# A change to a kernel

A Trainium2 kernel in Tile. Each change is traced through the code before it is run; then its result is given, and at the end why.

## The inputs

From the reference program:

~~~python
D_MODEL = 1024
BATCH = 1
SEQ = 512
DEPTH = 1
CHUNK = 64
CONV_CH = D_MODEL
CONV_WIDTH = 31
SG_WIDTH = D_MODEL
SG_HEADS = 8
SG_HEAD_DIM = SG_WIDTH // SG_HEADS
SG_BLOCK = 128
N_GROUPS = 4
EXPERTS_PER_GROUP = 8
N_EXPERTS = N_GROUPS * EXPERTS_PER_GROUP
TOP_K = 2
D_EXPERT = D_MODEL // 2
EXPERT_BLOCK = 256
IN_COLS = 2 * CONV_CH + 2 * SG_WIDTH + 2 * D_MODEL
EPS = 1e-6
DEPTH_2 = 2
N_META = 16
MIX_WIDTH = D_MODEL
ATTN_WIDTH = MIX_WIDTH // 2
CONV_WIDTH_2 = MIX_WIDTH - ATTN_WIDTH
HEAD_DIM = 64
N_Q_HEADS = ATTN_WIDTH // HEAD_DIM
N_KV_HEADS = 2
GROUP = N_Q_HEADS // N_KV_HEADS
KV_WIDTH = N_KV_HEADS * HEAD_DIM
CONV_GROUPS = 8
CONV_K = 3
WINDOW = 128
BLOCK = 128
LEAD_PAD = BLOCK - N_META
ROPE_THETA = 500000.0
ROT_DIM = HEAD_DIM // 4
D_FF = 4 * D_MODEL
IN_WIDTH = ATTN_WIDTH + 2 * KV_WIDTH + 3 * CONV_WIDTH_2
_drawn_inputs = setup_inputs
def setup_inputs(seed=0):
    out = dict(first_inputs(seed))
    for name, value in second_inputs(seed + 1).items():
        if name != "x":
            out[name + "_2"] = value
    return out
def setup_inputs(seed=0):
    import zlib
    import numpy as np
    out = dict(_drawn_inputs(seed))
    spreads = {}
    factors = {'sg_ln_g': 8.712,
     'b_sg': 18.482,
     'b_router_group': 50.854,
     'b_router_expert': 31.675,
     'sinks_2': 8.0,
     'conv_b': 3.312,
     'conv_ln_g': 5.864,
     'conv_ln_b': 6.898,
     'b_conv_out': 2.813,
     'sg_ln_b': 23.046,
     'b_sg_out': 3.339,
     'b_out': 3.79,
     'norm_ffn_g': 5.009}
    for name, (base, spread) in spreads.items():
        noise = np.random.default_rng([zlib.crc32(name.encode()), seed]).standard_normal(out[name].shape)
        drawn = base * np.exp(spread * noise) if base else spread * noise
        out[name] = __import__('jax').numpy.asarray(drawn.astype(out[name].dtype))
    for name, factor in factors.items():
        out[name] = (out[name] * factor).astype(out[name].dtype)
    return out
~~~

## The kernel

This version passes the check below. Parts that the changes do not touch are left out, as marked.

~~~python
from collections import deque
from contextlib import ExitStack
import numpy as np
import concourse.bacc as _bacc
import concourse.bass as bass
import concourse.tile as tile
from concourse import mybir
from concourse.bass import ds
from concourse.bass_utils import run_bass_kernel_spmd
F32 = mybir.dt.float32
F32R = mybir.dt.float32r
BF16 = mybir.dt.bfloat16
# ... lines 13 to 16 left out
PSUM = bass.MemoryType.PSUM
D = 1024
KC = 8
T = 512
NT = 4
EPS = 1e-6
TAPS = 31
UNIT = 1024
NE = 32
# ... lines 26 to 31 stand in the diff
        for name, w in spec:
            self.at[name] = (n, w)
            n += w
        self.n = n
# ... lines 36 to 42 stand in the diff
    ("g4", 4), ("e8", 8), ("sort", 32), ("cap", 32), ("off", 1), ("pid", 1), ("p64", 1),
])
C2 = Cols([("pre", 8), ("post", 8), ("mpre", 8), ("mpost", 8), ("ag", 4), ("cg", 4), ("cw", 12)])
class Stream:
    def __init__(self, nc, raw, parts, ahead):
        self.nc, self.raw, self.parts, self.ahead = nc, raw, parts, ahead
        self.todo, self.ready, self.split = deque(), deque(), 0
    def plan(self, *sources):
        self.todo.extend((s, True) for s in sources)
    def plan_raw(self, *sources):
        self.todo.extend((s, False) for s in sources)
    def _emit(self):
        nc = self.nc
        src, cut = self.todo.popleft()
        src = src() if callable(src) else src
        w = self.raw.tile([128, UNIT], F32, tag="raw", name="raw")
        nc.sync.dma_start(w, src)
        if not cut:
            self.ready.append((w, None))
            return
        hi = self.parts.tile([128, UNIT], F32R, tag="whi", name="whi")
        lo = self.parts.tile([128, UNIT], F32R, tag="wlo", name="wlo")
        nc.scalar.activation(hi, w, AF.Copy)
# ... lines 66 to 71 stand in the diff
        if u[1] is not None:
            self.split -= 1
        return u
    def prefetch(self, n):
        while self.todo and (not self.ready or self.split < n and len(self.ready) - self.split < 6):
            self._emit()
class Kernel:
    def __init__(self, tc, a, dbg=None):
        self.tc, self.nc, self.a, self.dbg = tc, tc.nc, a, dbg or {}
        self.bg = deque()
    def run_bg(self, n):
        while n > 0 and self.bg:
            n -= self.bg.popleft()()
    def split(self, hi, lo, src):
        self.nc.scalar.activation(hi, src, AF.Copy)
        self.nc.vector.tensor_tensor(lo, src, hi.bitcast(F32), op=ALU.subtract)
    def mm3(self, out, whi, wlo, xhi, xlo, first, last):
        mm = self.nc.tensor.matmul
        mm(out, whi, xhi, start=first, stop=False)
        mm(out, whi, xlo, start=False, stop=False)
        mm(out, wlo, xhi, start=False, stop=last)
    def dense(self, ps, x, w=None):
        hi, lo = w or self.ws.get()
        for k in range(KC):
            s = slice(k * 128, (k + 1) * 128)
            self.mm3(ps, hi[:, s], lo[:, s], x[k][0], x[k][1], k == 0, k == KC - 1)
    def mm3x(self, out, shi, slo, whi, wlo, first, last):
        mm = self.nc.tensor.matmul
        mm(out, shi, whi, start=first, stop=False)
        mm(out, shi, wlo, start=False, stop=False)
        mm(out, slo, whi, start=False, stop=last)
    def rstd_cols(self, ps, r, tiles, acc, mean):
        nc = self.nc
        for i, (o, n) in enumerate(tiles):
            nc.tensor.matmul(ps[:n, i:i + 1], acc[:, o:o + n], mean, start=True, stop=True)
        for s in self.runs(tiles):
            n = tiles[s.start][1]
            nc.scalar.activation(r[:n, s], ps[:n, s], AF.Sqrt, bias=self.eps[:n])
            nc.vector.reciprocal(r[:n, s], r[:n, s])
    @staticmethod
    def runs(tiles):
        s = 0
        while s < len(tiles):
            e = s
            while e < len(tiles) and tiles[e][1] == tiles[s][1]:
                e += 1
            yield slice(s, e)
            s = e
    def diag(self, out, r, tiles):
        for i, (o, n) in enumerate(tiles):
            self.nc.vector.tensor_scalar(out[:n, o:o + n], self.ident[:n, :n], r[:n, i:i + 1], None, op0=ALU.mult)
    def bcast(self, ps, r, diag, tiles):
        self.diag(diag, r, tiles)
        self.nc.tensor.matmul(ps, self.ones, diag, start=True, stop=True)
# ... lines 126 to 132 stand in the diff
        self.mean = pool.tile([128, 128], F32, name="mean")
        nc.vector.memset(self.mean, 1.0 / D)
        self.eps = pool.tile([128, 1], F32, name="eps")
        nc.vector.memset(self.eps, EPS)
# ... lines 137 to 147 stand in the diff
    def col(self, name, i):
        o, _ = C1.at[name]
        return self.c1[:, o + i:o + i + 1]
    TT = [(i * 128, 128) for i in range(NT)]
    def chunk(self, name, dt=F32):
        return self.ck.tile([128, T], dt, tag="ck", bufs=39, name=name)
    def bank(self, name, shape=(128, T)):
# ... lines 155 to 367 stand in the diff
        wr = rp.tile([128, KC, 4 + NE], F32, name="wr")
        nc.sync.dma_start(wr, self.a["wr"])
        x = []
        for c in range(KC):
            x.append(self.chunk("x0"))
            nc.sync.dma_start(x[c], self.a["xT"][c])
        acc, hg = self.chunk("acc"), [None] * KC
        tok = rt.tile([128, NT, D], F32, name="tok")
        pl = [self.bank("pl") for _ in range(NT)]
        def tokens(c):
# ... lines 378 to 380 left out
            p = self.bank("pt")
# ... lines 382 to 384 left out
        for c in range(KC):
# ... lines 386 to 389 left out
            nc.vector.tensor_scalar(hg[c], x1[c], self.col("g_ffn", c), None, op0=ALU.mult)
            if c == 0:
                nc.scalar.activation(acc, x1[c], AF.Square)
            else:
                sq = self.chunk("sq")
# ... lines 395 to 398 left out
                nc.scalar.activation(rp.tile([128, 1], F32, name="warm"), self.eps, AF.Sqrt)
        tokens(KC - 1)
        return acc, tok, pl
    def warm(self, n):
        p = self.bank("warm")
        for _ in range(n):
            self.nc.tensor.matmul(p.rearrange("p (a b) -> p a b", a=4), self.ones_b,
                                  self.ones_b[:, None, :].to_broadcast([128, 4, 128]), start=True, stop=True)
    def router(self, acc, tok, pl, rp):
        nc, a = self.nc, self.a
        V, tt = nc.vector, nc.vector.tensor_tensor
# ... lines 410 to 413 left out
        def first(name, vals, m, iota, n):
# ... lines 415 to 425 left out
        nc.sync.dma_start(br, bass.AP(tensor=a["br"].tensor, offset=a["br"].offset, ap=[[0, 128], [1, n]]))
        pr, r = self.bank("pr"), new("r", NT)
        self.rstd_cols(pr, r, self.TT, acc, self.mean[:, :1])
        L = new("L", NT, n)
        for t in range(NT):
            V.scalar_tensor_tensor(L[:, t], pl[t][:, :n], r[:, t:t + 1], br, op0=ALU.mult, op1=ALU.add)
        hh, hl = [[None] * 2 for _ in range(NT)], [[None] * 2 for _ in range(NT)]
# ... lines 433 to 436 left out
        self.hh, self.hl = hh, hl
# ... lines 438 to 442 left out
        gl, el = L[:, :, 0:4], L[:, :, 4:n].rearrange("p t (g e) -> p t g e", g=4)
        gm = new("gm", NT)
        V.tensor_reduce(gm, gl, op=ALU.max, axis=AX.X)
# ... lines 446 to 449 left out
        tt(m4, el, og[:, :, :, None].to_broadcast([128, NT, 4, 8]), op=ALU.mult)
# ... lines 451 to 453 left out
        V.tensor_reduce(v1, e8, op=ALU.max, axis=AX.X)
        o1 = first("e1", e8, v1, self.cst("e8"), 8)
        V.scalar_tensor_tensor(e8, o1, -3.0e38, e8, op0=ALU.mult, op1=ALU.add)
        V.tensor_reduce(v2, e8, op=ALU.max, axis=AX.X)
        o2 = first("e2", e8, v2, self.cst("e8"), 8)
        A = []
        for i, o in enumerate((o1, o2)):
            A.append(new(f"A{i}", NT, 4, 8))
            tt(A[i], og[:, :, :, None].to_broadcast([128, NT, 4, 8]), o[:, :, None, :].to_broadcast([128, NT, 4, 8]),
               op=ALU.mult)
        A = [t.rearrange("p t g e -> p t (g e)") for t in A]
# ... lines 465 to 470 stand in the diff
            o = pk[:, t * NE:(t + 1) * NE]
            for s in range(t):
                nc.tensor.matmul(o, self.ones_b, Ab[:, s], start=s == 0, stop=False)
            nc.tensor.matmul(o, self.tri_b, Ab[:, t], start=t == 0, stop=True)
        pn = self.bank("pn")
# ... lines 476 to 550 left out
        def keys_rows(i):
            pb, kb = self.bank("pb"), self.chunk("keyb")
# ... lines 553 to 572 left out
        def begin():
            self.xg, self.onehot = {}, {}
            self.setup(0)
            self.warm(8)
            lower(0)
            lower(1)
            self.gather(0, 0, 1, 2, 3)
            order()
            weights()
            self.gather(0, 4, 5)
            self.gather(0, 6, 7)
# ... lines 584 to 597 left out
    def steps(groups):
        out, due = [], None
        for g, blocks in enumerate(groups):
            for b, ps in enumerate(blocks):
# ... lines 602 to 605 left out
                due = ("down", g, b, 0)
        return out + [due]
    def expert_units(self):
        we, nc = self.a["we"], self.nc
        state = {}
        def src(p, j):
            def get():
                if p < NSTAT:
                    return we[p, j]
                if p not in state:
                    state[p] = nc.sync.value_load(self.eoi[0:1, p:p + 1], min_val=0, max_val=NE - 1)
                return we[ds(state[p], 1), j].rearrange("o p n -> (o p) n")
# ... lines 618 to 624 left out
    def setup(self, g):
        blocks, table = self.groups[g], self.rwp if g else self.rw
        nb = len(blocks)
        P = []
# ... lines 629 to 639 left out
        self.xg[g] = [[self.chunk("xg", F32R) for _ in range(4)] for _ in blocks]
        self.onehot[g] = P
    def gather(self, g, *cs):
        blocks, P = self.groups[g], self.onehot[g]
        n = 128 * len(blocks)
        pg = [self.bank("pg") for _ in cs]
        for s, src in enumerate((self.hh, self.hl)):
# ... lines 647 to 656 left out
    def experts(self, x1, rp, rest):
        nc, ws = self.nc, self.ws
        V, mm = nc.vector, nc.tensor.matmul
        groups, xg, onehot = self.groups, self.xg, self.onehot
# ... lines 661 to 746 left out
        class Spread:
            def __init__(self):
                self.pieces, self.left, self.credit = deque(), 1, 0.0
            def put(self, pieces, slots, wait):
                self.pieces.extend(pieces)
                self.left, self.credit, self.wait = slots, 0.0, wait
# ... lines 753 to 767 left out
        def later(batch):
            if batch:
                combines.run(99)
                combines.put([lambda c=c: combine(batch, c) for c in range(KC)], 32, 4)
        rest = deque(rest)
        batch, prev = [], None
        steps = self.steps(groups)
# ... lines 775 to 812 left out
        V, mm = nc.vector, nc.tensor.matmul
        tt, ts, stt = V.tensor_tensor, V.tensor_scalar, V.scalar_tensor_tensor
# ... lines 815 to 898 left out
    MID = 272
# ... lines 900 to 903 left out
        return self.p2.tile([128, 2, 512], F32, tag="mm", bufs=3, name=name)
    def b2(self, name):
        return self.p2.tile([128, 512], F32, tag="b", bufs=2, name=name)
# ... lines 907 to 917 left out
    def products(self, units, outs, x, hook=None, order=range(KC)):
        mm = self.nc.tensor.matmul
        for n, k in enumerate(order):
            if hook:
                hook(n)
            s = slice(k * 128, (k + 1) * 128)
            for (hi, lo), parts in zip(units, outs):
                for i, (w, xi) in enumerate(((hi, 0), (hi, 1), (lo, 0))):
                    for o, cols in parts:
                        mm(o, w[:, s], x[k][xi][:, cols], start=n == 0 and i == 0, stop=n == KC - 1 and i == 2)
# ... lines 928 to 933 left out
        u, ps = self.ws.get(), self.pair("p")
# ... lines 935 to 949 left out
        us, ps = [self.ws.get(2) for _ in range(3)], [self.pair("p") for _ in range(3)]
# ... lines 951 to 971 left out
        us, ps = [self.ws.get(2 - i) for i in range(3)], [self.pair("p") for _ in range(3)]
# ... lines 973 to 992 left out
        def __init__(self, k, mean, meta, cols=None):
            self.k, self.mean, self.meta, self.cols = k, mean, meta, cols
            self.acc = [k.c2.tile([128, k.MID], F32, tag="acc", bufs=4, name="acc") for _ in range(2)]
# ... lines 996 to 1008 left out
            sq = k.c2.tile([128, k.MID], F32, tag="sq", bufs=2, name="sq")
# ... lines 1010 to 1016 left out
            pr, r = k.b2("pr"), k.c2.tile([128, 4], F32, tag="r", bufs=6, name="r")
# ... lines 1018 to 1031 left out
        def diag(self, hf, r, tiles):
            k, nc = self.k, self.k.nc
            self.d[hf] = d = k.c2.tile([128, k.MID], F32, tag="d", bufs=2, name="d")
            for i, (o, n) in enumerate(tiles):
                o -= hf * k.MID
                nc.vector.tensor_scalar(d[:n, o:o + n], k.ident[:n, :n], r[:n, i:i + 1], None, op0=ALU.mult)
# ... lines 1038 to 1051 left out
                t = k.c2.tile([128, 4], F32, tag="pw", bufs=4, name="pw")
# ... lines 1053 to 1063 left out
                t = [k.c2.tile([128, 4], F32, tag="pw", bufs=4, name="pw") for _ in range(2)]
# ... lines 1065 to 1073 left out
        o, _ = C2.at[name]
# ... lines 1075 to 1082 left out
    def block2(self, h, out):
        nc, a = self.nc, self.a
        V = nc.vector
        tt, ts, stt = V.tensor_tensor, V.tensor_scalar, V.scalar_tensor_tensor
# ... lines 1087 to 1091 left out
        mean = self.mean[:, :1]
# ... lines 1093 to 1107 left out
        sx, sg = self.chunk2("sx"), self.chunk2("sg")
# ... lines 1109 to 1130 left out
        us, ps = [self.ws.get(2 - i) for i in range(3)], [self.pair("p") for _ in range(3)]
        self.products(us, [self.parts(p, True) for p in ps], aa, first)
        squares(KC - 1)
        early = []
# ... lines 1135 to 1144 left out
            pr, r = self.b2("pr"), self.c2.tile([128, 3, 5], F32, name="rf")
# ... lines 1146 to 1171 left out
        for l in range(2):
# ... lines 1173 to 1285 left out
            def tile(t):
                u = Tile()
                u.nq, u.q0 = 128, NM + t * 128
                u.k0 = 0 if t == 0 else u.q0 - 128
                u.ncol = 144 if t == 0 else 256
                u.m0 = 256 - u.ncol
                own = vtok[:, t * 128:t * 128 + 128]
                if t == 0:
                    u.blocks = [(0, NM, vmeta), (NM, 128, own)]
                else:
                    u.blocks = [(0, 128, vtok[:, t * 128 - 128:t * 128]), (128, 128, own)]
                return u
# ... lines 1298 to 1377 left out
            def gated(i, hf, p, c):
                tt(yB[i + 1][:, c], p, yB[i + 1][:, c], op=ALU.mult)
                cb.add(hf, yB[i + 1][:, c])
                if (hf, i) == (0, 1):
                    ca.stats(1)
                if (hf, i) == (1, 0):
                    ca.spread(1)
                    attn_outs(1)
            def conv_out(hf):
                c = self.half(meta, hf)
                def weighted(n):
                    f = yB[n - 4][:, c]
                    if hf == 0:
                        ys[n] = self.hl2("y")
                    stt(f, f, col("cg", n - 4), cb.pb[hf], op0=ALU.mult, op1=ALU.mult)
                    act(ys[n][0][:, c], f, AF.Copy)
                def lower(n):
                    tt(ys[n][1][:, c], yB[n - 4][:, c], ys[n][0][:, c].bitcast(F32), op=ALU.subtract)
                return range(4, KC), weighted, lower
# ... lines 1397 to 1411 left out
            def added(o, chain, gain, dst, pre):
                def make(hf):
                    cols = self.half(meta, hf)
                    def normed(c):
                        stt(o[c][:, cols], o[c][:, cols], col(gain, c), chain.pb[hf], op0=ALU.mult, op1=ALU.mult)
# ... lines 1417 to 1428 left out
            sq, hid, ff = Chain(mean, meta), [], []
            early = []
# ... lines 1431 to 1434 left out
            pw = None
            for qt in range(4):
# ... lines 1437 to 1445 left out
                for c in range(len(hid), KC):
                    p, view = self.dense2(am, meta)
                    t, hl = self.chunk2("t"), self.hl2("h")
# ... lines 1449 to 1453 left out
                for c in range(KC if qt < 3 else 5):
# ... lines 1455 to 1463 left out
                    if qt == 2 and c == 0:
                        pw = sq.powers()
# ... lines 1466 to 1473 left out
            if last:
                def put(make):
                    def out_(hf):
                        order, normed, plus = make(hf)
# ... lines 1478 to 1488 left out
            else:
                aa, early = [None] * KC, []
# ... lines 1491 to 1500 left out
def units_dense(w):
    k, m = w.shape
    return w.reshape(k // 128, 128, m // 128, 128).transpose(2, 1, 0, 3).reshape(m // 128, 128, k)
# ... lines 1504 to 1507 left out
def interleave(a, b):
    k, m = a.shape
    return np.stack([a.reshape(k, m // 128, 128), b.reshape(k, m // 128, 128)], axis=2).reshape(k, 2 * m)
# ... lines 1511 to 1527 left out
def shape_consts():
    p, rows = np.arange(128), lambda v: np.broadcast_to(np.asarray(v), (128, len(v)))
    e = np.arange(NE)
    v = {
# ... lines 1532 to 1536 left out
        "cap": rows(np.where((e >= NSTAT) & (e < NSTAT + NHEAVY), 128, 64)),
        "off": np.where((p >= 32) & (p < 64), 32, 0)[:, None], "pid": p[:, None], "p64": p[:, None] % 64 + KEY * (p[:, None] // 64),
    }
    return np.concatenate([v[n] for n in CS.at], axis=1).astype(np.float32)
def pack(i):
    f = lambda n: np.asarray(i[n], dtype=np.float32)
    w_in, b_in = f("w_in")[0], f("b_in")[0]
    blocks = [w_in[:, j * D:(j + 1) * D] for j in range(6)]
    bb = [b_in[j * D:(j + 1) * D] for j in range(6)]
    cols = lambda v: v.reshape(-1, 128).T
    o = {}
    o["xT"] = np.ascontiguousarray(f("x")[0].T.reshape(KC, 128, T))
    o["cs"] = shape_consts()
    vals = {
        "g_mix": cols(f("norm_mix_g")[0]), "b_a1": cols(bb[0]), "b_a2": cols(bb[1]), "b_u": cols(bb[2]),
        "b_ga": cols(bb[4]), "b_gb": cols(bb[5]), "conv_b": cols(f("conv_b")[0]),
# ... lines 1553 to 1568 stand in the diff
    o["br"] = np.concatenate([f("b_router_group")[0], f("b_router_expert")[0]])[None]
    gate, up, dn = f("w_expert_gate")[0], f("w_expert_up")[0], f("w_expert_down")[0]
    we = np.empty((NE, 12, 128, UNIT), np.float32)
    for j, w in ((0, gate), (1, up)):
        we[:, j:8:2] = w.reshape(NE, 4, 2, 128, 512).transpose(0, 1, 3, 2, 4).reshape(NE, 4, 128, UNIT)
    we[:, 8:] = dn.reshape(NE, 4, 128, D)
    o["we"] = we
    heads = np.concatenate([np.arange(n * 64, n * 64 + 64) for n in HEADS])
    o["rope"], o["rot"], o["mask"] = rope_consts()
    o["metaT"] = f("meta_tokens_2").T.reshape(KC, 128, 16)
    o["sinks"] = f("sinks_2")[:, HEADS]
    c2, w2 = [], []
    for l in range(2):
# ... lines 1582 to 1586 left out
        c2.append(np.concatenate([v[n] for n in C2.at], axis=1))
        w = f("w_in_2")[l]
        wq, wk, wv, wb, wc, wh = np.split(w, [512, 640, 768, 1280, 1792], axis=1)
        w2.append(units_dense(np.concatenate([wk, wv, wq[:, heads], interleave(wc, wh), wb], axis=1)))
        wo = f("w_out_2")[l]
        w2.append(units_dense(np.concatenate([wo[:512][heads], wo[512:]], axis=0)))
        up, dn = f("w_up_2")[l], f("w_down_2")[l]
        for qt in range(4):
            w2.append(units_dense(up[:, qt * D:(qt + 1) * D]))
            w2.append(units_dense(dn[qt * D:(qt + 1) * D]))
    o["c2"], o["w2"] = np.stack(c2, axis=1), np.concatenate(w2)
    return {k: np.ascontiguousarray(v) for k, v in o.items()}
def body(tc, a):
    nc = tc.nc
    with ExitStack() as es:
        k = Kernel(tc, a)
        cp = es.enter_context(tc.tile_pool(name="cp", bufs=1))
        raw = es.enter_context(tc.tile_pool(name="raw", bufs=8))
# ... lines 1605 to 1611 stand in the diff
        h = [cp.tile([128, Kernel.N2], F32, tag=f"h{c}", name=f"h{c}") for c in range(KC)]
        x2 = [t[:, Kernel.NM:] for t in h]
        for c in range(KC):
            nc.gpsimd.dma_start(h[c][:, :Kernel.NM], a["metaT"][c])
        nc.gpsimd.dma_start(k.c2t, a["c2"])
        with ExitStack() as e1:
            k.ck = e1.enter_context(tc.tile_pool(name="ck", bufs=1))
            k.ps = e1.enter_context(tc.tile_pool(name="ps", bufs=1, space=PSUM))
# ... lines 1620 to 1626 stand in the diff
                with tc.tile_pool(name="rp", bufs=1, side="right", reuse_waits="tile") as rp:
                    k.experts(x2, rp, rest)
                with tc.tile_pool(name="ro", bufs=1, side="right", reuse_waits="tile") as ro:
                    k.overflow(x2, ro)
        k.c2 = es.enter_context(tc.tile_pool(name="c2", bufs=1, reuse_waits="tile"))
        k.p2 = es.enter_context(tc.tile_pool(name="p2", bufs=1, space=PSUM, reuse_waits="tile"))
        k.block2(h, a["out"])
def kernel(**inputs):
# ... lines 1635 to 1637 left out
    a["out"] = nc.dram_tensor("out_0", [KC, 128, T], F32, kind="ExternalOutput").ap()
# ... lines 1639 to 1641 left out
    return np.ascontiguousarray(r.results[0]["out_0"].reshape(D, T).T)[None]
~~~

## The check

Each version is built for the chip and then run in the instruction-level simulator with its race detector on. The run must end, and the outputs must be finite and agree with the reference within bounds. A version can fail by a data race, a semaphore race, a deadlock, NaN or inf, wrong values, a read of memory that it has not written, or a refusal by the build. The simulator fills memory that was never written with NaN and refuses most reads of bytes that still belong to an earlier tile. Tile gives a tile its slot at its first write; tiles of one tag take their slots in the order in which the code first writes them, while other ready work may be reordered; a deadlock over slots is found when the kernel is built.

## Change 1, to the kernel above

~~~diff
--- before.py
+++ after.py
@@ -26,6 +26,8 @@
 NSTAT = 2
 NHEAVY = 6
 KEY = 1024
+EARLY = 3
+STEP = 0.64
 class Cols:
     def __init__(self, spec):
         self.at, n = {}, 0
@@ -36,7 +38,7 @@
 C1 = Cols([
     ("g_mix", 8), ("b_a1", 8), ("b_a2", 8), ("b_u", 8), ("b_ga", 8), ("b_gb", 8),
     ("conv_b", 8), ("cln_g", 8), ("cln_b", 8), ("b_co", 8), ("b_so", 8), ("b_out", 8),
-    ("g_ffn", 8), ("g_fin", 8), ("conv_w", 8 * TAPS),
+    ("g_ffn", 8), ("g_fin", 8), ("g_sg", 8), ("conv_w", 8 * TAPS),
 ])
 CS = Cols([
     ("ident", 128), ("tri", 128), ("ii", 64), ("eye32", 32), ("iota64", 64), ("iota128", 128), ("iota32", 32),
@@ -66,6 +68,27 @@
         nc.vector.tensor_tensor(lo, w, hi.bitcast(F32), op=ALU.subtract)
         self.ready.append((hi, lo))
         self.split += 1
+    def begin(self, n, parts, loads):
+        self.first = [self.todo.popleft()[0] for _ in range(n)]
+        loads, m = deque(loads), UNIT // parts
+        w = [self.raw.tile([128, UNIT], F32, tag="raw", name="raw") for _ in range(n)]
+        for s in self.first:
+            self.ready.append((self.parts.tile([128, UNIT], F32R, tag="whi", name="whi"),
+                               self.parts.tile([128, UNIT], F32R, tag="wlo", name="wlo")))
+            self.split += 1
+        self.cuts = deque()
+        for j in range(parts):
+            for i in range(n):
+                s = slice(j * m, j * m + m)
+                self.nc.sync.dma_start(w[i][:, s], self.first[i][:, s])
+                self.cuts.append((w[i], self.ready[i], s))
+                for _ in range(KC // parts // n):
+                    loads.popleft()()
+    def cut(self, n):
+        for _ in range(n):
+            w, (hi, lo), s = self.cuts.popleft()
+            self.nc.scalar.activation(hi[:, s], w[:, s], AF.Copy)
+            self.nc.vector.tensor_tensor(lo[:, s], w[:, s], hi[:, s].bitcast(F32), op=ALU.subtract)
     def get(self, ahead=None):
         self.prefetch(1 + (self.ahead if ahead is None else ahead))
         u = self.ready.popleft()
@@ -126,7 +149,6 @@
     def consts(self, pool):
         nc, a = self.nc, self.a
         self.cs = pool.tile([128, CS.n], F32, name="cs")
-        nc.scalar.dma_start(self.cs, a["cs"])
         self.ident = self.cst("ident")
         self.ones = pool.tile([128, 128], F32, name="ones")
         nc.vector.memset(self.ones, 1.0)
@@ -137,11 +159,12 @@
         self.ones_b = pool.tile([128, 128], BF16, name="ones_b")
         nc.vector.memset(self.ones_b, 1.0)
         self.tri_b = pool.tile([128, 128], BF16, name="tri_b")
-        nc.vector.tensor_copy(self.tri_b, self.cst("tri"))
         self.cp = pool
         self.c1 = pool.tile([128, C1.n], F32, name="c1")
-        nc.scalar.dma_start(self.c1, a["c1"])
         self.c2t = pool.tile([128, 2, C2.n], F32, name="c2t")
+    def load_consts(self, name, *cols):
+        s = slice(*(cols or (None,)))
+        self.nc.sync.dma_start(getattr(self, name)[:, s], self.a[name][:, s])
     def cst(self, name, n=None):
         o, w = CS.at[name]
         return self.cs[:, o:o + (n or w)]
@@ -155,213 +178,314 @@
         return self.ps.tile(list(shape), F32, tag="bank", bufs=8, name=name)
     def block1(self, x1):
         nc, tc, a, ws = self.nc, self.tc, self.a, self.ws
-        chunk, bank, aux = self.chunk, self.bank, self.bank
+        chunk, bank, col = self.chunk, self.bank, self.col
+        tt, ts, stt, act = nc.vector.tensor_tensor, nc.vector.tensor_scalar, nc.vector.scalar_tensor_tensor, nc.scalar.activation
+        mm = nc.tensor.matmul
+        bg, due, state = deque(), [], {"credit": 0.0}
+        def spend(us):
+            state["credit"] -= us
+        def tick(us=STEP):
+            state["credit"] = min(state["credit"] + us, 2.0)
+            for e in list(due):
+                e[0] -= 1
+                if e[0] <= 0:
+                    due.remove(e)
+                    e[1]()
+            while bg and state["credit"] > 0:
+                us, f = bg.popleft()
+                spend(us)
+                f()
+        def later(steps, f):
+            due.append([steps, f])
+        def unit():
+            spend(1.13)
+            return ws.get()
+        def products(ps, x, tail=0):
+            w = [unit() for _ in ps]
+            steps = [(i, k) for k in range(KC - tail) for i in range(len(ps))] if not tail else \
+                [(i, k) for i in range(len(ps)) for k in range(KC - tail)]
+            steps += [(i, k) for i in range(len(ps)) for k in range(KC - tail, KC)]
+            for i, k in steps:
+                s = slice(k * 128, (k + 1) * 128)
+                self.mm3(ps[i], w[i][0][:, s], w[i][1][:, s], x[k][0], x[k][1], k == 0, k == KC - 1)
+                tick()
         with ExitStack() as es:
             rp = es.enter_context(tc.tile_pool(name="rp1", bufs=1, side="right", reuse_waits="tile"))
             def tmp(name, dt=F32):
-                return rp.tile([128, T], dt, tag="tmp", bufs=4, name=name)
+                return rp.tile([128, T], dt, tag="tmp", bufs=5, name=name)
             def small(name):
                 return rp.tile([128, NT], F32, tag="small", bufs=4, name=name)
-            x = []
-            for c in range(0, KC, 2):
-                xc = chunk("x0"), chunk("x0")
-                for i in range(2):
-                    nc.sync.dma_start(xc[i], a["xT"][c + i])
-                x += xc
-            acc = tmp("acc")
+            act(rp.tile([128, 1], F32, name="early"), self.eps, AF.Sqrt)
+            self.warm(22)
+            self.load_consts("c1", 0, 8)
+            ws.begin(2, 2, [lambda c=c: nc.sync.dma_start(x1[c], a["xT"][c]) for c in range(KC)])
+            self.load_consts("cs")
+            self.load_consts("c1", 8, C1.n)
+            xg, xn, acc = [], [], tmp("acc")
             for c in range(KC):
-                if c == 0:
-                    nc.scalar.activation(acc, x[c], AF.Square)
-                else:
-                    sq = tmp("sq")
-                    nc.scalar.activation(sq, x[c], AF.Square)
-                    nc.vector.tensor_tensor(acc, acc, sq, op=ALU.add)
-            pr, r = aux("pr"), small("r")
-            self.rstd_cols(pr, r, self.TT, acc, self.mean[:, :1])
-            diag, pb = tmp("diag"), aux("pb")
-            self.bcast(pb, r, diag, self.TT)
-            xn = []
-            for c in range(KC):
-                n = tmp("xn")
-                nc.vector.scalar_tensor_tensor(n, x[c], self.col("g_mix", c), pb, op0=ALU.mult, op1=ALU.mult)
-                hl = chunk("xnh", F32R), chunk("xnl", F32R)
+                if c % 4 == 0:
+                    ws.cut(2)
+                hi, lo = chunk("gh", F32R), chunk("gl", F32R)
+                act(hi, x1[c], AF.Copy, scale=col("g_mix", c))
+                stt(lo, x1[c], col("g_mix", c), hi.bitcast(F32), op0=ALU.mult, op1=ALU.subtract)
+                xg.append((hi, lo))
+            sq = tmp("sq")
+            act(sq, x1[0], AF.Square)
+            for c in range(1, KC):
+                last, sq = sq, tmp("sq")
+                act(sq, x1[c], AF.Square)
+                tt(acc, last if c == 1 else acc, sq, op=ALU.add)
+            rsb = rp.tile([128, T], F32, name="rsb")
+            def rms():
+                pr, r = bank("pr"), small("r")
+                self.rstd_cols(pr, r, self.TT, acc, self.mean[:, :1])
+                diag = tmp("diag")
+                self.diag(diag, r, self.TT)
+                later(4, lambda: rms_rows(diag))
+            def rms_rows(diag):
+                pb = bank("pb")
+                mm(pb, self.ones, diag, start=True, stop=True)
+                act(rsb, pb, AF.Copy)
+                bg.extend((1.3, lambda c=c: normed(c)) for c in range(KC))
+                bg.append(first.pop())
+            def normed(c):
+                n, hl = tmp("xn"), (chunk("xnh", F32R), chunk("xnl", F32R))
+                stt(n, x1[c], col("g_mix", c), rsb, op0=ALU.mult, op1=ALU.mult)
                 self.split(*hl, n)
                 xn.append(hl)
+            wst = rp.tile([128, 8, 128], F32, name="wst")
             rows = {}
-            for i, n in enumerate(("b_v", "ln_g", "ln_b", "b_sg")):
-                for h in range(2):
-                    rows[n, h] = chunk("row")
-                    nc.scalar.dma_start(rows[n, h], bass.AP(
-                        tensor=a["rows"].tensor, offset=a["rows"].offset + i * D + h * T, ap=[[0, 128], [1, T]]))
-            wst = rp.tile([128, 8, 128], F32, name="wst")
-            nc.scalar.dma_start(wst, a["wsT"])
-            nc.gpsimd.memset(wst[64:128, :, 0:64], 0.0)
             ypad = TAPS - 1
-            A, y = [], []
+            A, y = [None] * KC, x1
             def tap(c, i):
                 s = A[c][:, i:i + T]
                 w = self.c1[:, C1.at["conv_w"][0] + c * TAPS + i:][:, :1]
                 if i == 0:
-                    y.append(x1[c])
-                    nc.vector.tensor_scalar(y[c], s, w, self.col("conv_b", c), op0=ALU.mult, op1=ALU.add)
+                    act(y[c], s, AF.Identity, bias=col("conv_b", c), scale=w)
                 else:
-                    nc.vector.scalar_tensor_tensor(y[c], s, w, y[c], op0=ALU.mult, op1=ALU.add)
-                return 1
-            def add_acc(dst, src):
-                nc.vector.tensor_tensor(dst, dst, src, op=ALU.add)
-                return 1
-            s1 = chunk("s1")
+                    stt(y[c], s, w, y[c], op0=ALU.mult, op1=ALU.add)
+            def sum_y(c):
+                if c == 1:
+                    state["s1"] = tmp("s1")
+                tt(state["s1"], y[0] if c == 1 else state["s1"], y[c], op=ALU.add)
+            def taps(c):
+                for i in range(TAPS):
+                    bg.append((0.66 if i else 0.05, lambda c=c, i=i: tap(c, i)))
+                if c:
+                    bg.append((0.6, lambda c=c: sum_y(c)))
+            def gate_a(c, p2):
+                sg = tmp("sg")
+                act(sg, p2, AF.Sigmoid, bias=col("b_a2", c))
+                return sg
+            def gated(c, p1, sg):
+                A[c] = rp.tile([128, T + ypad], F32, tag="A", bufs=KC, name="A")
+                nc.gpsimd.memset(A[c][:, :ypad], 0.0)
+                stt(A[c][:, ypad:], p1, col("b_a1", c), sg, op0=ALU.add, op1=ALU.mult)
+            def scaled(p):
+                t = tmp("t")
+                tt(t, p, rsb, op=ALU.mult)
+                return t
+            first = []
             for c in range(KC):
                 p2, p1 = bank("p"), bank("p")
-                self.dense(p2, xn)
-                sg = tmp("sg")
-                nc.scalar.activation(sg, p2, AF.Sigmoid, bias=self.col("b_a2", c))
-                self.run_bg(5)
-                self.dense(p1, xn)
-                ac = rp.tile([128, T + ypad], F32, tag="A", bufs=KC, name="A")
-                nc.gpsimd.memset(ac[:, :ypad], 0.0)
-                nc.vector.scalar_tensor_tensor(ac[:, ypad:], p1, self.col("b_a1", c), sg, op0=ALU.add, op1=ALU.mult)
-                A.append(ac)
-                for i in range(TAPS):
-                    self.bg.append(lambda c=c, i=i: tap(c, i))
-                if c == 0:
-                    self.bg.append(lambda: nc.vector.tensor_copy(s1, y[0]) and 1)
+                if c < EARLY:
+                    if c == 1:
+                        later(2, rms)
+                    if c == 0:
+                        products([p2, p1], xg)
+                    else:
+                        products([p2], xg)
+                        products([p1], xg)
+                    def early(c=c, p2=p2, p1=p1):
+                        sg = gate_a(c, scaled(p2))
+                        gated(c, scaled(p1), sg)
+                        taps(c)
+                    (bg if c else first).append((1.9, early))
+                    if c == EARLY - 1:
+                        while len(xn) < KC:
+                            spend(bg[0][0])
+                            bg.popleft()[1]()
                 else:
-                    self.bg.append(lambda c=c: add_acc(s1, y[c]))
-                self.run_bg(5)
+                    products([p2], xn)
+                    sg = gate_a(c, p2)
+                    products([p1], xn)
+                    spend(0.66)
+                    gated(c, p1, sg)
+                    taps(c)
+                if c == 2:
+                    nc.sync.dma_start(wst, a["wsT"])
+                    nc.gpsimd.memset(wst[64:128, :, 0:64], 0.0)
+            ones_r = rp.tile([2, 128], F32R, name="ones_r")
+            act(ones_r, self.ones[:2], AF.Copy)
+            for h in range(2):
+                def row(i, n=1):
+                    return bass.AP(tensor=a["rows"].tensor, offset=a["rows"].offset + i * D + h * T, ap=[[0, n], [1, T]])
+                b, lo = chunk("bv")[:2], chunk("bvl", F32R)[:2]
+                nc.sync.dma_start(b, row(0, 2))
+                rows["v", h] = chunk("bvh", F32R)[:2]
+                self.split(rows["v", h], lo, b)
+                nc.sync.dma_start(rows["v", h][1:2], lo[1:2])
+                spend(0.6)
+                for i in (1, 2):
+                    rows[i, h] = chunk("sgr")[:2]
+                    nc.vector.memset(rows[i, h], 1.0)
+                    nc.sync.dma_start(rows[i, h][i - 1:i], row(i))
             v = [[None] * 2 for _ in range(NT)]
-            st = [rp.tile([128, 2, 6], F32, tag="st", bufs=NT, name="st") for _ in range(NT)]
+            st = rp.tile([128, NT, 2, 6], F32, name="st")
             for h in range(2):
                 pv = [bank("pv") for _ in range(NT)]
                 for q in range(4):
-                    hi, lo = ws.get()
+                    hi, lo = unit()
                     for kk in range(2):
                         k, s = 2 * q + kk, slice(kk * 512, kk * 512 + 512)
                         for t in range(NT):
-                            ts = slice(t * 128, t * 128 + 128)
-                            xh, xl = xn[k][0][:, ts], xn[k][1][:, ts]
-                            nc.tensor.matmul(pv[t], xh, hi[:, s], start=k == 0, stop=False)
-                            nc.tensor.matmul(pv[t], xh, lo[:, s], start=False, stop=False)
-                            nc.tensor.matmul(pv[t], xl, hi[:, s], start=False, stop=k == KC - 1)
-                    self.run_bg(5)
+                            o = slice(t * 128, t * 128 + 128)
+                            xh, xl = xn[k][0][:, o], xn[k][1][:, o]
+                            mm(pv[t], xh, hi[:, s], start=k == 0, stop=False)
+                            mm(pv[t], xh, lo[:, s], start=False, stop=False)
+                            mm(pv[t], xl, hi[:, s], start=False, stop=False)
+                            if k == KC - 1:
+                                mm(pv[t], ones_r, rows["v", h], start=False, stop=True)
+                        tick(4 * STEP)
                 for t in range(NT):
-                    vt = chunk("v")
-                    nc.vector.tensor_tensor(vt, pv[t], rows["b_v", h], op=ALU.add)
-                    nc.scalar.activation(vt, vt, AF.Gelu)
-                    v[t][h] = vt
-            def ln_v(t):
+                    v[t][h] = chunk("v")
+                    act(v[t][h], pv[t], AF.Gelu)
+            def v_stats(t):
                 for h in range(2):
-                    nc.vector.bn_stats(st[t][:, h], v[t][h])
-                mv = rp.tile([128, 2], F32, tag="mv", bufs=NT, name="mv")
-                nc.vector.bn_aggr(mv, st[t])
-                sd = small("sd")
-                nc.scalar.activation(sd[:, :1], mv[:, 1:2], AF.Sqrt, bias=self.eps)
-                nc.vector.reciprocal(sd[:, :1], sd[:, :1])
+                    nc.vector.bn_stats(st[:, t, h], v[t][h])
+            mv = rp.tile([128, NT, 2], F32, name="mv")
+            sd, nm = small("sd"), small("nm")
+            def v_scale():
+                for t in range(NT):
+                    nc.vector.bn_aggr(mv[:, t], st[:, t])
+                act(sd, mv[:, :, 1], AF.Sqrt, bias=self.eps)
+                nc.vector.reciprocal(sd, sd)
+                stt(nm, mv[:, :, 0], -1.0, sd, op0=ALU.mult, op1=ALU.mult)
+            def v_norm(t):
                 for h in range(2):
-                    nc.vector.tensor_scalar(v[t][h], v[t][h], mv[:, 0:1], sd[:, :1], op0=ALU.subtract, op1=ALU.mult)
-                    nc.vector.tensor_tensor(v[t][h], v[t][h], rows["ln_g", h], op=ALU.mult)
-                    nc.vector.tensor_tensor(v[t][h], v[t][h], rows["ln_b", h], op=ALU.add)
-                return 8
+                    act(v[t][h], v[t][h], AF.Identity, bias=nm[:, t:t + 1], scale=sd[:, t:t + 1])
+            def sg_bias():
+                for h in range(2):
+                    pw = bank("pw")
+                    mm(pw[0:1], self.ones[:, 0:1], wst[:, 4 * h:4 * h + 4].rearrange("p h q -> p (h q)"), start=True, stop=True)
+                    act(rows[2, h][0:1], pw[0:1], AF.Copy)
+            sgb = [chunk("sgb") for _ in range(2)]
+            def sg_rows(i):
+                pw = bank("pw")
+                for h in range(4):
+                    o = slice(h * 128, h * 128 + 128)
+                    mm(pw[:, o], rows[1, i][:, o], rows[2, i][:, o], start=True, stop=True)
+                act(sgb[i], pw, AF.Copy)
             u = []
             for c in range(KC):
                 p = bank("p")
-                self.dense(p, xn)
+                products([p], xn)
                 uc = chunk("u")
-                nc.scalar.activation(uc, p, AF.Gelu, bias=self.col("b_u", c))
+                act(uc, p, AF.Gelu, bias=col("b_u", c))
                 u.append(uc)
-                if c % 2 == 0:
-                    ln_v(c // 2)
+                if c < NT:
+                    spend(1.2)
+                    v_stats(c)
+                    if c == NT - 1:
+                        spend(1.0)
+                        v_scale()
                 else:
-                    self.run_bg(8)
-            s = []
-            gb0 = bank("p")
-            self.dense(gb0, xn)
-            def gate_b(c, p):
-                g = tmp("gb")
-                nc.scalar.activation(g, p, AF.Sigmoid, bias=self.col("b_gb", c))
-                return g
-            g0 = gate_b(0, gb0)
-            for h in range(KC):
-                p = aux("psg")
+                    v_norm(c - NT)
+                if c == 4:
+                    sg_bias()
+                if c > 5:
+                    sg_rows(c - 6)
+            s = [None] * KC
+            def head(h):
+                p, sv = bank("psg"), tmp("sv")
                 for t in range(NT):
-                    nc.tensor.matmul(p[:, t * 128:(t + 1) * 128], v[t][h // 4][:, (h % 4) * 128:(h % 4) * 128 + 128],
-                                     wst[:, h, :], start=True, stop=True)
-                sv = tmp("sv")
-                nc.vector.tensor_tensor(
-                    sv.rearrange("p (t q) -> p t q", t=NT), p.rearrange("p (t q) -> p t q", t=NT),
-                    rows["b_sg", h // 4][:, None, (h % 4) * 128:(h % 4) * 128 + 128].to_broadcast([128, NT, 128]), op=ALU.add)
-                nc.vector.tensor_tensor(sv, sv, u[h], op=ALU.mult)
-                hl = chunk("sh", F32R), chunk("sl", F32R)
-                self.split(*hl, sv)
-                s.append(hl)
+                    mm(p[:, t * 128:(t + 1) * 128], v[t][h // 4][:, (h % 4) * 128:(h % 4) * 128 + 128],
+                       wst[:, h, :], start=True, stop=True)
+                spend(1.9 - 0.85)
+                stt(sv.rearrange("p (t q) -> p t q", t=NT), p.rearrange("p (t q) -> p t q", t=NT), col("g_sg", h),
+                    sgb[h // 4][:, None, (h % 4) * 128:(h % 4) * 128 + 128].to_broadcast([128, NT, 128]),
+                    op0=ALU.mult, op1=ALU.add)
+                tt(sv, sv, u[h], op=ALU.mult)
+                s[h] = chunk("sh", F32R), chunk("sl", F32R)
+                self.split(*s[h], sv)
             mixb = []
-            for c in range(KC):
-                if c:
-                    p = bank("p")
-                    self.dense(p, xn)
-                    g = gate_b(c, p)
-                    self.run_bg(6)
+            def gate_b(c):
+                p = bank("p")
+                products([p], xn)
+                mixb.append(chunk("gb"))
+                act(mixb[c], p, AF.Sigmoid, bias=col("b_gb", c))
+            def sg_out(c):
+                p = bank("p")
+                products([p], s)
+                spend(0.66)
+                stt(mixb[c], p, col("b_so", c), mixb[c], op0=ALU.add, op1=ALU.mult)
+            for c in range(4):
+                gate_b(c)
+                head(2 * c)
+                head(2 * c + 1)
+            for c in range(4):
+                gate_b(c + 4)
+                sg_out(c)
+            for c in range(4, KC):
+                sg_out(c)
+            yn = []
+            def cn_mean():
+                state["mu"] = bank("mu")
+                mm(state["mu"], self.mean, state["s1"], start=True, stop=True)
+                for f in [(0.7, lambda c=c: cn_sub(c)) for c in range(KC)]:
+                    bg.append(f)
+            def cn_sub(c):
+                tt(y[c], y[c], state["mu"], op=ALU.subtract)
+                sq = tmp("sq")
+                act(sq, y[c], AF.Square)
+                if c == 0:
+                    state["sq"] = sq
                 else:
-                    g = g0
-                p = bank("p")
-                self.dense(p, s)
-                m = chunk("mixb")
-                nc.vector.scalar_tensor_tensor(m, p, self.col("b_so", c), g, op0=ALU.add, op1=ALU.mult)
-                mixb.append(m)
-                self.run_bg(6)
-            yn = [None] * KC
-            state = {}
-            def cn_mean():
-                state["mu"] = aux("mu")
-                nc.tensor.matmul(state["mu"], self.mean, s1, start=True, stop=True)
-                return 1
-            def cn_sub(c):
-                nc.vector.tensor_tensor(y[c], y[c], state["mu"], op=ALU.subtract)
-                if c == 0:
-                    state["acc"] = chunk("acc2")
-                    nc.scalar.activation(state["acc"], y[c], AF.Square)
-                else:
-                    sq = tmp("sq")
-                    nc.scalar.activation(sq, y[c], AF.Square)
-                    nc.vector.tensor_tensor(state["acc"], state["acc"], sq, op=ALU.add)
-                return 2
+                    spend(0.6)
+                    if c == 1:
+                        state["acc"] = tmp("acc2")
+                    tt(state["acc"], state["sq"] if c == 1 else state["acc"], sq, op=ALU.add)
+                if c == KC - 1:
+                    later(3, cn_rstd)
             def cn_rstd():
-                pr, r = aux("pr"), small("r")
+                pr, r = bank("pr"), small("r")
                 self.rstd_cols(pr, r, self.TT, state["acc"], self.mean[:, :1])
                 diag = tmp("diag")
-                state["r"] = aux("pb")
-                self.bcast(state["r"], r, diag, self.TT)
-                return 2
+                self.diag(diag, r, self.TT)
+                later(4, lambda: cn_rows(diag))
+            def cn_rows(diag):
+                state["r"] = bank("pb")
+                mm(state["r"], self.ones, diag, start=True, stop=True)
+                for f in [(1.3, lambda c=c: cn_out(c)) for c in range(KC)]:
+                    bg.append(f)
             def cn_out(c):
-                nc.vector.tensor_tensor(y[c], y[c], state["r"], op=ALU.mult)
-                nc.scalar.activation(y[c], y[c], AF.Silu, bias=self.col("cln_b", c), scale=self.col("cln_g", c))
-                yn[c] = chunk("yh", F32R), chunk("yl", F32R)
+                tt(y[c], y[c], state["r"], op=ALU.mult)
+                act(y[c], y[c], AF.Silu, bias=col("cln_b", c), scale=col("cln_g", c))
+                yn.append((chunk("yh", F32R), chunk("yl", F32R)))
                 self.split(*yn[c], y[c])
-                return 2
-            self.bg.append(cn_mean)
-            for c in range(KC):
-                self.bg.append(lambda c=c: cn_sub(c))
-            self.bg.append(cn_rstd)
-            for c in range(KC):
-                self.bg.append(lambda c=c: cn_out(c))
+            bg.append((0.0, lambda: later(2, cn_mean)))
             ga = []
             for c in range(KC):
                 p = bank("p")
-                self.dense(p, xn)
-                g = chunk("ga")
-                nc.scalar.activation(g, p, AF.Sigmoid, bias=self.col("b_ga", c))
-                ga.append(g)
-                self.run_bg(7)
-            self.run_bg(10 ** 6)
+                products([p], xn)
+                ga.append(chunk("ga"))
+                act(ga[c], p, AF.Sigmoid, bias=col("b_ga", c))
+            while bg or due:
+                state["credit"] = 1.0
+                tick()
             mix = []
+            def conv_out(c, p):
+                stt(ga[c], p, col("b_co", c), ga[c], op0=ALU.add, op1=ALU.mult)
+                tt(mixb[c], mixb[c], ga[c], op=ALU.add)
+                mix.append((chunk("mh", F32R), chunk("ml", F32R)))
+                self.split(*mix[c], mixb[c])
+            p = [bank("p") for _ in range(3)]
+            products(p, yn)
             for c in range(KC):
-                p = bank("p")
-                self.dense(p, yn)
-                nc.vector.scalar_tensor_tensor(ga[c], p, self.col("b_co", c), ga[c], op0=ALU.add, op1=ALU.mult)
-                nc.vector.tensor_tensor(mixb[c], mixb[c], ga[c], op=ALU.add)
-                hl = chunk("mh", F32R), chunk("ml", F32R)
-                self.split(*hl, mixb[c])
-                mix.append(hl)
+                if c > 2:
+                    p.append(bank("p"))
+                    products(p[c:], yn)
+                conv_out(c, p[c])
         return mix
     def mixed(self, x1, mix, rp, rt):
         nc = self.nc
@@ -465,6 +589,7 @@
         As, Ab = new("As", NT, NE), new("Ab", NT, NE, dt=BF16)
         tt(Ab, A[0], A[1], op=ALU.add)
         tt(As, A[0], A[1], op=ALU.add)
+        V.tensor_copy(self.tri_b, self.cst("tri"))
         self.warm(42)
         pk = self.bank("pk")
         for t in range(NT):
@@ -1553,16 +1678,18 @@
         "cln_g": cols(f("conv_ln_g")[0]), "cln_b": cols(f("conv_ln_b")[0]),
         "b_co": cols(f("b_conv_out")[0]), "b_so": cols(f("b_sg_out")[0]), "b_out": cols(f("b_out")[0]),
         "g_ffn": cols(f("norm_ffn_g")[0]), "g_fin": cols(f("norm_final_g")),
+        "g_sg": cols(f("sg_ln_g")[0]),
         "conv_w": f("conv_w")[0].reshape(TAPS, KC, 128).transpose(2, 1, 0).reshape(128, -1),
     }
     o["c1"] = np.concatenate([vals[n] for n in C1.at], axis=1)
-    o["rows"] = np.stack([bb[3], f("sg_ln_g")[0], f("sg_ln_b")[0], f("b_sg")[0].reshape(-1)])
+    o["rows"] = np.stack([bb[3], f("sg_ln_b")[0], f("b_sg")[0].reshape(-1)])
     o["wsT"] = f("w_sg")[0].transpose(2, 0, 1)
     o["w1"] = np.concatenate([
         units_dense(interleave(blocks[1], blocks[0])),
         units_rows(blocks[3], 512),
         units_dense(blocks[2]),
-        units_dense(interleave(blocks[5], f("w_sg_out")[0])),
+        units_dense(blocks[5][:, :4 * 128]), units_dense(interleave(blocks[5][:, 4 * 128:], f("w_sg_out")[0][:, :4 * 128])),
+        units_dense(f("w_sg_out")[0][:, 4 * 128:]),
         units_dense(blocks[4]), units_dense(f("w_conv_out")[0]), units_dense(f("w_out")[0]),
     ])
     o["wr"] = np.concatenate([f("w_router_group")[0], f("w_router_expert")[0]], axis=1).reshape(KC, 128, -1).transpose(1, 0, 2)
@@ -1605,7 +1732,7 @@
         parts = es.enter_context(tc.tile_pool(name="parts", bufs=5))
         es.enter_context(tc.manual_schedule())
         k.consts(cp)
-        k.ws = Stream(nc, raw, parts, 2)
+        k.ws = Stream(nc, raw, parts, 3)
         k.ws.plan(*[a["w1"][i] for i in range(a["w1"].shape[0])])
         k.expert_units()
         k.ws.plan(*[a["w2"][i] for i in range(a["w2"].shape[0])])
@@ -1620,7 +1747,6 @@
             mix = k.block1(x2)
             with tc.tile_pool(name="rs", bufs=1, side="right", reuse_waits="tile") as rs:
                 with tc.tile_pool(name="rt", bufs=1, side="right", reuse_waits="tile") as rt:
-                    k.ws.ahead = 3
                     acc, tok, pl = k.mixed(x2, mix, rs, rt)
                     begin, rest = k.router(acc, tok, pl, rs)
                     begin()
~~~

### Trace

1. The diff in order.
- `EARLY`, `STEP`, `g_sg` in C1: eight more columns of `c1`.
- `Stream.begin/cut`: raw, `whi` and `wlo` tiles for the first two units.
- `consts`/`load_consts`: the `cs` and `c1` loads move to the sync queue inside `block1`.
- `block1`: rewritten. Tags `ck` (39), `tmp` (4 to 5), `small` (4), `bank` (8), `A`; new tiles `early`, `rsb`, `nm`, `ones_r`, while `st` and `mv` become one tile each. `gb` moves from `tmp` to `ck`.
- `router`: the `tri_b` copy.
- `pack`: `rows` has 3 rows; the order of `w1` changes.
- `body`: `Stream` ahead is 3 from the start.

2. `begin(2, 2, loads)`: m = 512, four half-unit DMAs, each followed by 8//2//2 = 2 loads, so all eight `loads.popleft()` succeed. `cuts` holds (unit 0, first half), (unit 1, first half), then the second halves. `ws.cut(2)` at c = 0 and c = 4 uses all four. Both tiles of each unit are complete before `products` reads them.

3. Are constants written before their readers? `load_consts("c1", 0, 8)` precedes `col("g_mix", c)`. `cs` and `c1[8:]` are loaded before `diag` and `b_a2`. `tri_b` is now copied before `nc.tensor.matmul(o, self.tri_b, ...)`. The first `Sqrt` and `warm` need only `eps` and `ones_b`, set by memset. The printed reads close.

4. `y = x1`: can a tap overwrite x before its readers? `later(2, rms)` is queued at c = 1. `rms` runs on tick 2 and `rms_rows` on tick 6 of that trip's 16. It queues normed(0..7), then the early(0) from `first.pop()`. early(1) is appended at the end of c = 1, later still. Every `tap(c, 0)` is therefore emitted after all `normed` calls, and Tile orders the write after those reads. `rsb` is written before its first use in `scaled`. At c = 2 the loop `while len(xn) < KC` completes xn before c = 3 uses it.

5. `sum_y`: taps(0) are queued ahead of taps(1), so `s1` is begun from complete y[0] and y[1]. early(2) may run after some later taps, but it only delays one summand. It still precedes the cn lambda by far, since many taps are queued after it. The sum holds all eight.

6. Values. `rows["v", h]` holds hi in row 0 and, by DMA, lo in row 1. The `ones_r` matmul adds both and carries `stop=True`. `rows[1]` is (ln_b, 1) and `rows[2]` is (column sum of wst, b_sg); their product is ln_b·sum + b_sg, and `g_sg` scales the head. This equals the removed arithmetic. The `w1` order is gate 0..3, then gate 4 / sg 0, ..., gate 7 / sg 3, then sg 4..7, which matches the three loops.

7. `parts` with 5 buffers and ahead 3. A two-unit product holds 1 popped + 4 = 5. The three-unit product on `yn` reaches 6: the sixth cut waits for unit 1's matmuls. Those need only written units and finished `yn`, on PE, while the blocked instructions are on ACT and VectorE. That wait resolves.

8. `tmp` with 5: even if an early fell in a trip c ≥ 3, sg, s1, t, the second sg and the second t would make 5 at most. It fits.

9. `ck` has 39 slots (`bufs=39` is unchanged). First phase: 16 gh/gl + 16 xn = 32. At the end of the u loop: xn 16, v 8, u 8, sgb 2 = 34. First mixb loop, head 2: xn 16, v 8, u 5, sgb 2, gb 2, s 6 = 39. Head 6: xn 16, v 4, u 1, sgb 1, gb 4, s 14 = 40. Does that stop for good? The 40th tile is the `sl` write on VectorE. Head 7's matmuls on PE are the last readers of v[t][1] and do not need that `sl`, so four slots come back. This is only a wait.

10. Second loop: `gate_b(c + 4)` then `sg_out(c)`. At entry: xn 16, gb 4, s 16 = 36. gb4, gb5, gb6 make 39. At c = 3, `act(mixb[7], p, AF.Sigmoid, ...)` wants a 40th slot. What can be released? xn is read by all eight `ga` products, far later. Each gb stays live into `conv_out`. Each s tile is read by every `sg_out`, last in `sg_out(7)`. So gb7 needs `sg_out(7)`'s matmuls on some s tile first.

11. Can PE reach `sg_out(7)` meanwhile? The units following gate 7 are sg 3, 4, 5, 6, 7. At the `get` for gate 7, `prefetch(4)` leaves three cut behind it: sg 3, 4 and 5. The cuts of sg 6 and 7 are emitted by the gets of sg 3 and sg 4, after the gb7 activation in code, and their `nc.scalar.activation(hi, w, AF.Copy)` is on ScalarE. The Trainium skill states that ScalarE's queue is strict FIFO. With ScalarE's order kept as written, gb7 stands ahead of those cuts. PE does sg 3..5, then waits for `hi` of sg 6; `sg_out(7)` never starts; no s tile is released; gb7 never gets a slot. That is a cycle.

12. Did the removed code have the same count? It kept the gate in `tmp` and wrote `mixb` after `self.dense(p, s)`. For the eighth there were 16 + 16 + 7 = 39 live, and s was finished by the matmuls that the write itself awaited. So 39 sufficed there; moving the gate to `ck` ahead of four `sg_out` calls raises the need to 40. The only escape is the builder moving the later cuts ahead of gb7. `tc.manual_schedule()` is entered in `body`, which suggests written order, though its definition is not printed.

13. Weighing: initialisation, overwriting of x, and arithmetic close. The slot cycle on `ck` does not depend on timing if ScalarE keeps code order, and it would be found when the kernel is built. The forecast is a deadlock over slots, with builder reordering of ScalarE work as the remaining doubt.

Verdict before the run: it deadlocks (chance of passing: 25 in 100).

### Result

The version was refused by the build.

~~~text
ValueError: only gpsimd can initiate dmas that cast (dtypes that differ, or float32r to float32r), but attempted to cast in_=AP(tensor=Tile(name='bvl_890', shape=VecI64([128, 512]), dtype=dt.float32r, base_partition=0, manual_sbuf_range=None, manual_base_name=None, donated_from=None), offset=512, ap=[[512, 1], [1, 512]], const_val=None, runtime_checks=(), dep_tracking_offset=None) to out=AP(tensor=Tile(name='bvh_892', shape=VecI64([128, 512]), dtype=dt.float32r, base_partition=0, manual_sbuf_range=None, manual_base_name=None, donated_from=None), offset=512, ap=[[512, 1], [1, 512]], const_val=None, runtime_checks=(), dep_tracking_offset=None)
  line 1766, in kernel: body(tc, a)
  line 1747, in body: mix = k.block1(x2)
  line 327, in block1: nc.sync.dma_start(rows["v", h][1:2], lo[1:2])
~~~

## Trying a fix

The message refuses the copy of `bvl_890` row 1 into `bvh_892`. Both are float32r, which counts as a cast, and only gpsimd may issue it. The change set this off with `nc.sync.dma_start(rows["v", h][1:2], lo[1:2])`; trace step 6 checked its values only. The repair tried here issues that copy from gpsimd and keeps float32r for the matmul with `ones_r`; the other printed DMAs of the change move F32. The refusal came while `block1` was being traced, before slots were judged, so the cycle of steps 10 to 12 remains: 16 xn, 16 s and 8 gates need 40 of 39 `ck` slots. `tmp` has room by then, so the eighth gate goes there, without enlarging a pool.

~~~diff
--- before.py
+++ after.py
@@ -325,5 +325,5 @@
                 rows["v", h] = chunk("bvh", F32R)[:2]
                 self.split(rows["v", h], lo, b)
-                nc.sync.dma_start(rows["v", h][1:2], lo[1:2])
+                nc.gpsimd.dma_start(rows["v", h][1:2], lo[1:2])
                 spend(0.6)
                 for i in (1, 2):
@@ -413,5 +413,5 @@
                 p = bank("p")
                 products([p], xn)
-                mixb.append(chunk("gb"))
+                mixb.append(tmp("gb") if c == KC - 1 else chunk("gb"))
                 act(mixb[c], p, AF.Sigmoid, bias=col("b_gb", c))
             def sg_out(c):
~~~

The gpsimd queue may carry the float32r copy, and lo is already rounded, so its values stay. With seven gates in `ck` the second loop needs 16 + 16 + 7 = 39 slots. The eighth gate holds one of five `tmp` slots until `conv_out`; beside it stand at most acc2 and two sq, or s1 early on. Remaining doubts are the forward waits of steps 7 and 9, total SBUF space, and code that the refusal kept from being traced. Chance of passing: 69 in 100.

The patched version was refused by the build.

~~~text
ValueError: Not enough space for pool "rp1" with 33.875 kb per partition, max_allocated=0 in MemoryType.SB. There was 32.75 kb per partition left
  Pool allocated at kernel.py:213
  line 1766, in kernel: body(tc, a)
  line 1728, in body: with ExitStack() as es:
~~~

### A second try, on top of the first

The first fault is gone: the gpsimd copy was accepted, and a space fault behind it now shows. Pool `rp1` wants 33.875 kb per partition where 32.75 kb is left, 1.125 kb too much. The change added a fifth `tmp` buffer, 512 × 4 bytes = 2 kb, and `rsb`, another 2 kb, with only small tiles beside them; the removed `rows` tiles had lain in `ck`. A repair must free 1.125 kb, in `rp1` or in the other pools. Dropping the fifth `tmp` buffer would break the count of step 8, and shrinking `ck` would touch later phases. `rsb` can live in `ck`: `rms_rows` writes it beside 16 gh/gl, 16 xn follow, making 33 of 39, and its last reader is `early` for c = 2, long before the 39-slot loops.

~~~diff
--- before.py
+++ after.py
@@ -236,5 +236,5 @@
                 act(sq, x1[c], AF.Square)
                 tt(acc, last if c == 1 else acc, sq, op=ALU.add)
-            rsb = rp.tile([128, T], F32, name="rsb")
+            rsb = chunk("rsb")
             def rms():
                 pr, r = bank("pr"), small("r")
~~~

`rp1` falls to 31.875 kb, under 32.75. `early` for c = 2 stands behind two sets of taps, about 40 units of credit; trips 3 to 7 earn about 36 and the pv phase about 30, so `rsb` should be released during pv, before v, u and s crowd `ck`. The seven-gate loop then still needs 39. Slots had not been judged when the space was refused, so the forward waits and left-out pools remain the doubt. Chance of passing: 70 in 100.

The patched version passed the check.

The run confirms that the gpsimd copy is accepted and that `rp1` fits; on a chip the patched version was not run. The patch cures both refusals. The gate hunk was never tested alone: the first try's "the cycle of steps 10 to 12 remains" is a forecast that no run bore out or refuted. Given up are the sync queue for that copy, one `tmp` slot from the eighth gate on, and a `ck` slot while `rsb` lives.

## Why change 1 failed

The Trainium skill's page on DMA bandwidth and descriptors gives the deciding rule: a float32r source is read as float32, so a float32r destination always casts, and a cast during DMA is for GpSimd only. Before the change, `rows` held F32 tiles, of which VectorE added the `b_v` ones to `pv[t]`, and the float32r tiles that `block1` made were filled by `split`, so its printed loads cast nothing.

The second fault is one of space: the slots of all tags and the single tiles of a pool must fit together in what the other pools leave of a partition. Before, the pool had four `tmp` slots and no `rsb`.

On a chip. The build refuses this version, so no program exists and nothing reaches a chip.

The trace in hindsight. Step 6 has the arithmetic right but is where the first fault was missed. It took "by DMA, lo in row 1" for its value alone and never asked whether `nc.sync` may start that copy. The two `F32R` arguments a few lines apart, with the cast rule for DMA, would have shown the refusal. Step 1 lists the new tiles, and step 8 counts the `tmp` slots, but no step totals the bytes of `rp1`, where the second refusal arose.

Steps 9 to 11 recount correctly: 39 at head 2, 40 at head 6, 36 at entry to the second loop, and a 40th tile at the eighth gate. The slot cycle they forecast was never judged, because the build stopped at the copy in the only version that has it. The patched version still reaches 40 at head 6, which supports step 9's finding that this wait resolves. It no longer has the eighth-gate demand, since that gate lies in `tmp`, so its pass neither proves nor refutes the cycle.

Step 12 miscounts the removed code: `s1 = chunk("s1")` also sits in `ck` until `cn_mean`, which is queued only after that loop, so the seventh `mixb` already makes 16 + 16 + 7 + 1 = 40. The removed code got past that because the units for the last gate and the last `self.dense(p, s)` were cut before that write, so PE could finish with `s`; 39 slots sufficed by a wait that resolves, not by a lower count. Step 13 ranked the cycle first although a refused instruction is met sooner. Step 5 is wrong that `early(2)` may run after some later taps: `bg` is first in, first out, and `early(2)` enters it before `taps(3)`. It is the taps of `c = 2`, queued when `early(2)` runs, that can follow later ones; the sum still holds all eight.

To carry over. When a change adds a DMA, check both dtypes against the issuing queue: dtypes that differ make a cast, a float32r destination counts as one even from a float32r source, and only gpsimd may start a DMA that casts. When it adds tiles or buffers to a pool, total the pool's bytes as well as its slots.
